# A change to a kernel

A Trainium2 kernel in Tile for eight cores. Each change is traced through the code before it is run; then its result is given, and at the end why.

## The inputs

From the reference program:

~~~python
D_MODEL = 1024
BATCH = 1
SEQ = 1024
DEPTH = 2
GRID_W = 64
CTX_LEN = 256
N_MIXERS = 4
N_A = (DEPTH + 3) // N_MIXERS
N_B = (DEPTH + 2) // N_MIXERS
N_C = (DEPTH + 1) // N_MIXERS
N_D = DEPTH // N_MIXERS
EPS = 1e-6
ROPE_THETA = 10000.0
Q_BLOCK = 128
D_RNN = 1280
RG_BLOCKS = 8
RG_BW = D_RNN // RG_BLOCKS
RG_CONV = 4
RG_CONV_LEFT = 2
RG_C = 8.0
NA_HEADS = 16
NA_DH = D_MODEL // NA_HEADS
NA_KR = 8
NA_KC = 16
GQA_HEADS = 16
GQA_KV = 4
GQA_GROUP = GQA_HEADS // GQA_KV
GQA_DH = D_MODEL // GQA_HEADS
DIFF_HEADS = 8
DIFF_DH = D_MODEL // (2 * DIFF_HEADS)
D_FF = 2816
FFN_CONV = 3
kernel_name = 'hybrid_interleaved_diffusion_trunk'
~~~

The reference program's inputs, by name, type and shape, before any split over the cores:

~~~text
x: bfloat16 [1, 1024, 1024]
c: bfloat16 [1, 1024]
ctx: bfloat16 [1, 256, 1024]
c_ctx: bfloat16 [1024]
mod_w: bfloat16 [2, 1024, 6144]
mod_b: bfloat16 [2, 6144]
norm1_g: bfloat16 [2, 1024]
norm2_g: bfloat16 [2, 1024]
rg_w_in: bfloat16 [1, 1024, 2560]
rg_conv_w: bfloat16 [1, 4, 1280]
rg_conv_b: bfloat16 [1, 1280]
rg_wa: bfloat16 [1, 2, 8, 160, 160]
rg_ba: bfloat16 [1, 2, 1280]
rg_wx: bfloat16 [1, 2, 8, 160, 160]
rg_bx: bfloat16 [1, 2, 1280]
rg_lam: bfloat16 [1, 2, 1280]
rg_w_out: bfloat16 [1, 1280, 1024]
na_w_in: bfloat16 [1, 1024, 3072]
na_rpb: bfloat16 [1, 16, 15, 31]
na_w_out: bfloat16 [1, 1024, 1024]
gqa_w_in: bfloat16 [0, 1024, 1536]
gqa_q_norm: bfloat16 [0, 64]
gqa_k_norm: bfloat16 [0, 64]
gqa_w_out: bfloat16 [0, 1024, 1024]
diff_w_in: bfloat16 [0, 1024, 3072]
diff_lq1: bfloat16 [0, 64]
diff_lk1: bfloat16 [0, 64]
diff_lq2: bfloat16 [0, 64]
diff_lk2: bfloat16 [0, 64]
diff_subln_g: bfloat16 [0, 128]
diff_w_out: bfloat16 [0, 1024, 1024]
ffn_w_up: bfloat16 [2, 1024, 5632]
ffn_conv_w: bfloat16 [2, 3, 5632]
ffn_conv_b: bfloat16 [2, 5632]
ffn_w_down: bfloat16 [2, 2816, 1024]
final_g: bfloat16 [1024]
~~~

## The kernel

This version passes the check below. Parts that the changes do not touch are left out, as marked.

~~~python
import numpy as np
import concourse.bass as bass
from concourse import mybir
from concourse.libnrt import PhysicalAddress, get_dma_mask_from_physical, logical_to_physical_core_id
A = mybir.ActivationFunctionType
O = mybir.AluOpType
BF = mybir.dt.bfloat16
F32 = mybir.dt.float32
GROUPS = [list(range(8))]
ALL8 = ("core_a", "core_b", "hbm")
EPS = 1e-6
NEG = -1e30
def input_shard_spec():
    return {
        "x": (None, ALL8, None),
        "ctx": (None, ALL8, None),
        "rg_conv_w": (None, None, ALL8),
        "rg_conv_b": (None, ALL8),
        "rg_wa": (None, None, ALL8, None, None),
        "rg_wx": (None, None, ALL8, None, None),
        "rg_ba": (None, None, ALL8),
        "rg_bx": (None, None, ALL8),
# ... lines 23 to 25 left out
def kernel(tc, ins, outs):
# ... lines 27 to 44 left out
    ET = mybir.EngineType
    def behind(dmas, trig):
        for d in dmas:
            tc.add_manual_dep(d.ins, trig.ins.name, Sync, reason="load behind the send")
    def exchange(items):
        with tc.collective(replica_groups=GROUPS, shared_outs=[d for d, _, _, _ in items], sems=1) as cc:
            (recv,) = cc.sems
            inc = 0
            for d, s, key, pat in items:
                inc += cc.remote_dma_broadcast_einops(d, s, remote_sem=recv, **{key: pat})
            cc.wait_inc(recv, inc, acquire=[d for d, _, _, _ in items])
            return cc.last_trigger
    PIECES = ((0, 1), (1, 3), (3, 5), (5, 7), (7, 8))
    PIECE_OF = [0, 1, 1, 2, 2, 3, 3, 4]
    with ExitStack() as es0:
        es0.enter_context(tc.manual_schedule(engines={ET.PE, ET.Activation, ET.DVE}))
        def opener(es, name):
            pl = es.enter_context(tc.sbuf_pool(name=name, bufs=1, reuse_waits="tile"))
            return lambda shape, dt, name: pl.tile(shape, dt, name=name)
        def psum(name, bufs=2):
            return tc.psum_pool(name=name, bufs=bufs, reuse_waits="tile")
        t = opener(es0, "persist")
        wd = t([128, 22, 1024], BF, "wd")
        wup = t([128, 8, 704], BF, "wup")
        prm = t([128, 60], F32, "prm")
        rgA = t([128, 11], F32, "rgA")
        rgC = t([64, 11], F32, "rgC")
        ffp = t([128, 3, 16], F32, "ffp")
        rpbT = t([31, 30], BF, "rpbT")
        bias = t([128, 15, 64], BF, "bias")
        gb = t([128, 1024], BF, "gb")
        resid = t([128, 8, 160], F32, "resid")
        sc = t([128, 8, 2], BF, "sc")
        MT = (2, 4, 6)
        modmine = [t([128, n, 2], F32, "modm%d" % l) for l, n in enumerate(MT)]
        modevery = [t([128, 8, 2 * n], F32, "mode%d" % l) for l, n in enumerate(MT)]
        gsl = [t([128, 8, 2], F32, "gs%d" % i) for i in range(4)]
        zp = [t([128, 8 * (b - a) * 160], BF, "zp%d" % p) for p, (a, b) in enumerate(PIECES)]
        rrt = t([128, 2], F32, "rrt")
        rrall = t([128, 1280], F32, "rrall")
        rbs = t([128, 160], F32, "rbs")
        shb = t([128, 8, 2], BF, "shb")
        wsm = t([128, 3, 2], F32, "wsm")
        nbs = t([128, 3, 2, 2], F32, "nbs")
        beff = t([128, 3, 2, 2], F32, "beff")
        mhalf = t([128, 2], F32, "mhalf")
        mst = t([128, 2], F32, "mst")
        dgr = t([128, 160], F32, "dgr")
        identf = t([128, 128], F32, "identf")
        ident = t([128, 128], BF, "ident")
        onesf = t([128, 128], F32, "onesf")
        ones = t([128, 128], BF, "ones")
        qt = t([128, 1], F32, "qt")
        dsrc = t([128, 512], BF, "dsrc")
        nc.sync.dma_start(out=identf[:], in_=ident_d[:, :])
        esL0 = ExitStack()
        esE = ExitStack()
        tL = opener(esL0, "L0")
        hA = tL([128, 8, 160], BF, "hA")
        hC = tL([32, 8, 160], BF, "hC")
        hallA = tL([128, 8, 160], BF, "hallA")
        hallB = tL([128, 2, 160], BF, "hallB")
        woA = tL([128, 8, 1024], BF, "woA")
        woB = tL([128, 2, 1024], BF, "woB")
        win = tL([128, 8, 2, 160], BF, "win")
        wgA = tL([128, 2, 2, 160], BF, "wgA")
        wgB = tL([128, 2, 2, 160], BF, "wgB")
        winC = tL([128, 8, 128], BF, "winC")
        modw1 = tL([128, 8, 768], BF, "modw1")
        modwB = wd[:, 16:20].rearrange("p a (b n) -> p (a b) n", b=2)
        dgA = tL([128, 4, 128], BF, "dgA")
        dgC = tL([128, 4, 128], BF, "dgC")
        pvs = [tL([128 if i < 2 else 64, 4], F32, "pv%d" % i) for i in range(3)]
        maskt = tL([128, 64], F32, "maskt")
        jmat = tL([31, 128], BF, "jmat")
        jmf = tL([31, 128], F32, "jmf")
        ffrows = tL([16, 352], BF, "ffrows")
        rprow = tL([30, 31], BF, "rprow")
        tE = opener(esE, "early")
        xin = tE([128, 1024], BF, "xin")
        cin = tE([32, 1024], BF, "cin")
        crow = tE([16, 128], BF, "crow")
        rows = tE([44, 128], BF, "rows")
        rgrows = tE([11, 160], BF, "rgrows")
        modwA = tE([128, 8, 256], BF, "modwA")
        sqx = tE([128, 1024], BF, "sqx")
        sqc = tE([32, 1024], BF, "sqc")
        ssx = tE([128, 2], F32, "ssx")
        dgx = tE([128, 160], BF, "dgx")
        warm = tE([128, 1], F32, "warm")
        nc.scalar.dma_start(out=crow[0:8], in_=ins["c"][0].rearrange("(k p) -> k p", p=128))
        nc.scalar.dma_start(out=crow[8:16], in_=ins["c_ctx"][:].rearrange("(k p) -> k p", p=128))
        nc.scalar.dma_start(out=rows[0:16], in_=ins["norm1_g"][:, :].rearrange("l (k p) -> (l k) p", p=128))
        nc.scalar.dma_start(out=rows[16:32], in_=ins["norm2_g"][:, :].rearrange("l (k p) -> (l k) p", p=128))
        mw0 = ins["mod_w"][0].rearrange("(k p) n -> p k n", p=128)
        nc.scalar.dma_start(out=xin[:], in_=ins["x"][0])
        nc.scalar.dma_start(out=cin[:], in_=ins["ctx"][0])
        nc.sync.dma_start(out=modwA[:], in_=mw0[:, :, bass.ds(pid * 256, 256)])
        for a_, n_, o_, l_ in ((32, 2, 0, 0), (34, 4, 2048, 0), (38, 6, 0, 1)):
            nc.sync.dma_start(out=rows[a_:a_ + n_], in_=ins["mod_b"][l_, bass.ds(pid * (128 * n_) + o_, 128 * n_)].rearrange("(k p) -> k p", p=128))
        nc.gpsimd.dma_start(out=rgrows[0:4], in_=ins["rg_conv_w"][0])
        nc.gpsimd.dma_start(out=rgrows[4:5], in_=ins["rg_conv_b"][:, :])
        nc.gpsimd.dma_start(out=rgrows[5:7], in_=ins["rg_ba"][0])
        nc.gpsimd.dma_start(out=rgrows[7:9], in_=ins["rg_bx"][0])
        nc.gpsimd.dma_start(out=rgrows[9:11], in_=ins["rg_lam"][0])
        w3 = ins["rg_w_in"][0].rearrange("(k p) n -> p k n", p=128)
        nc.sync.dma_start(out=win[:, :, 0, :], in_=w3[:, :, bass.ds(pid * 160 + 1280, 160)])
        nc.sync.dma_start(out=win[:, :, 1, :], in_=w3[:, :, bass.ds(pid * 160, 160)])
        nc.vector.memset(wgB[:], 0.0)
        for g, nm in enumerate(("rg_wa", "rg_wx")):
            nc.sync.dma_start(out=wgA[:, g], in_=ins[nm][0, :, 0, 0:128].rearrange("d p n -> p d n"))
            nc.sync.dma_start(out=wgB[0:32, g], in_=ins[nm][0, :, 0, 128:160].rearrange("d p n -> p d n"))
        nc.vector.memset(warm[:], 0.0)
        nc.scalar.activation(warm[:], warm[:], A.Silu)
        nc.vector.memset(onesf[:], 1.0)
        nc.vector.memset(ones[:], 1.0)
        nc.vector.memset(mst[:], 1.0)
        nc.vector.memset(mhalf[:], -0.5)
        nc.vector.memset(qt[:], 0.25 + 2.0 ** -24)
        nc.gpsimd.memset(dsrc[:], 0.0)
        nc.vector.tensor_copy(ident[:], identf[:])
        def md(l, mi):
            i, first = (2, 0) if l else ((0, 0) if mi < 2 else (1, 2))
            e = modevery[i][:].rearrange("p r (j c) -> p (r j) c", c=2)
            return e[:, (mi - first) * 8:(mi - first) * 8 + 8]
        def gains(l, which):
            base, mi = ((0, 1), (16, 4))[which]
            for cnd in range(2):
                nc.vector.scalar_tensor_tensor(gsl[2 * l + which][:, :, cnd], md(l, mi)[:, :, cnd], 1.0, prm[:, base + 8 * l:base + 8 * l + 8], O.add, O.mult)
        def mod_mm(ps, modw, i):
            for j in range(MT[i]):
                for k in range(8):
                    nc.tensor.matmul(ps[:, 2 * j:2 * j + 2], modw[:, k, j * 128:(j + 1) * 128], sc[:, k, :], start=(j == 0 and k == 0), stop=(k == 7), skip_group_check=True)
        def mod_send(i, ps):
            mine, every, n = modmine[i], modevery[i], MT[i]
            o = (32, 34, 38)[i]
            for cnd in range(2):
                nc.vector.tensor_tensor(mine[:, :, cnd], ps[:, 0:2 * n].rearrange("p (j c) -> p j c", c=2)[:, :, cnd], prm[:, o:o + n], O.add)
            return exchange([(every[:], mine[:].rearrange("p j c -> p (j c)"), "repeat", "R p f -> S p R f")])
        def zpv(p, nt):
            n = PIECES[p][1] - PIECES[p][0]
            return zp[p][:, 0:8 * n * nt].rearrange("p (r k t) -> p r k t", r=8, k=n)
        def parts(nt):
            return ((0, 0, 128), (1, 128, 160))[:1 if nt == 128 else 2]
        def square(pool, m, nt):
            sq = pool.tile([128, 160], BF, name="sq", bufs=4)
            nc.scalar.activation(sq[:, 0:nt], resid[:, m, 0:nt], A.Square)
            return sq
        def sq_mm(ss, sq, m, nt):
            nc.tensor.matmul(ss[:, 0:1], sq[:, 0:128], ones[:, 0:1], start=(m == 0), stop=(m == 7), skip_group_check=True)
            if nt == 160:
                nc.tensor.matmul(ss[0:32, 1:2], sq[:, 128:160], ones[:, 0:1], start=False, stop=(m == 7), skip_group_check=True)
        def dummies(ps, n, rhs=None):
            for _ in range(n):
                nc.tensor.matmul(ps[:, 0:512], ident[:], dsrc[:] if rhs is None else rhs, start=True, stop=True)
        def rstd(ss, nt):
            for n, c in ((128, 0), (32, 1))[:1 if nt == 128 else 2]:
                nc.vector.tensor_scalar(mst[0:n, c:c + 1], ss[0:n, c:c + 1], 1.0 / 1024, EPS, O.mult, O.add)
            w = 1 if nt == 128 else 2
            nc.gpsimd.tensor_tensor(rrt[:, 0:w], mst[:, 0:w], mhalf[:, 0:w], O.pow)
        def rstd_rows(ss, rb, nt):
            nc.vector.tensor_scalar(dgr[:, 0:128], identf[:], rrt[:, 0:1], None, O.mult)
            if nt == 160:
                nc.vector.tensor_scalar(dgr[0:32, 128:160], identf[0:32, 0:32], rrt[0:32, 1:2], None, O.mult)
            nc.tensor.matmul(rb[:, 0:128], onesf[:], dgr[:, 0:128], start=True, stop=True)
            if nt == 160:
                nc.tensor.matmul(rb[:, 128:160], onesf[0:32, :], dgr[0:32, 128:160], start=True, stop=True)
        def z_norm(pool, rb, p, nt):
            a, b = PIECES[p]
            zt = pool.tile([128, 2, nt], F32, name="zt", bufs=3)
            nc.vector.tensor_tensor(zt[:, 0:b - a], resid[:, a:b, 0:nt], rb[:, 0:nt].unsqueeze(1).broadcast_to([128, b - a, nt]), O.mult)
            return zt
        def z_mod(pool, zt, gs, shift, p, nt):
            a, b = PIECES[p]
            z = pool.tile([128, 2, nt], BF, name="zm", bufs=5)
            for k in range(a, b):
                for cnd, lo, hi in parts(nt):
                    i = k - a
                    if k % 2 == 0:
                        nc.scalar.activation(z[:, i, lo:hi], zt[:, i, lo:hi], A.Identity, bias=shift[:, k, cnd:cnd + 1], scale=gs[:, k, cnd:cnd + 1])
                    else:
                        nc.vector.tensor_scalar(z[:, i, lo:hi], zt[:, i, lo:hi], gs[:, k, cnd:cnd + 1], shift[:, k, cnd:cnd + 1], O.mult, O.add)
            return z[:, 0:b - a]
        def z_send(zs, nt):
            outs_ = [zpv(p, nt) for p in range(5)]
            with tc.collective(replica_groups=GROUPS, shared_outs=outs_, sems=5) as cc:
                incs = [cc.remote_dma_broadcast_einops(outs_[p], zs[p], remote_sem=cc.sems[p], repeat="R p k f -> S p R k f") for p in range(5)]
                for p in range(5):
                    cc.wait_inc(cc.sems[p], incs[p], acquire=[outs_[p]])
                return cc.last_trigger
        def boundary(pool, pp, ss, gs, shift, nt):
            dm = pp.tile([128, 512], F32, name="sm")
            dummies(dm, 4)
            rb = ss[:, 8:168]
            rstd(ss, nt)
            rstd_rows(ss, rb, nt)
            dummies(dm, 11)
            zs = []
            for p in range(5):
                zt = z_norm(pool, rb, p, nt)
                zs.append(z_mod(pool, zt, gs, shift, p, nt))
            return z_send(zs, nt)
        def zchunk(c, k, nt=160):
            p = PIECE_OF[k]
            z = zpv(p, nt)
            if c < 2:
                return z[:, 4 * c:4 * c + 4, k - PIECES[p][0], 0:128]
            return z[:, :, k - PIECES[p][0], 128:160]
        def pchunk(ps, c, rows_=slice(0, 128)):
            if c < 2:
                return ps[rows_, c, :].rearrange("p (r t) -> p r t", t=128)
            return ps[rows_, 2, 0:256].rearrange("p (r t) -> p r t", t=32)
        def flat(ps, rows_=slice(0, 128)):
            return ps[rows_].rearrange("p a b -> p (a b)")
        def proj(pp, specs, nt=160, mid=None):
            pss = [pp.tile([128, 3, 512], F32, name="big") for _ in specs]
# ... lines 261 to 271 left out
        def out_proj(pp, pool, phases, gate, nt, gs=None, between=None):
            ps0 = pp.tile([128, 3, 512], F32, name="big")
            ps1 = pp.tile([128, 3, 512], F32, name="big")
            ss = pp.tile([128, 512], F32, name="sm")
            def o(m):
                ps = (ps0, ps1)[m % 2]
                if m < 6:
                    return ps[:, m // 2, 0:nt]
                return ps[:, 0, 160:160 + nt]
# ... lines 281 to 290 left out
            for m in range(8):
                for i, (lhs, rhs) in enumerate(terms):
                    nc.tensor.matmul(o(m), lhs(m), rhs, start=(i == 0 and nph == 1), stop=(i == len(terms) - 1), skip_group_check=True)
                for cnd, a, b in parts(nt):
                    nc.vector.scalar_tensor_tensor(resid[:, m, a:b], o(m)[:, a:b], gate[:, m, cnd:cnd + 1], resid[:, m, a:b], O.mult, O.add)
                if gs is not None:
                    p = PIECE_OF[m]
                    if m == PIECES[p][0]:
                        zs.append(pool.tile([128, 2, nt], BF, name="zm", bufs=5))
# ... lines 300 to 310 left out
        def rra(nt):
            return rrall[:, 0:8 * nt].rearrange("p (r t) -> p r t", r=8)
        def rstd_send(ss, nt):
            rstd(ss, nt)
            def rest():
                rb = ss[:, 8:168]
                rstd_rows(ss, rb, nt)
                nc.vector.tensor_copy(rbs[:, 0:nt], rb[:, 0:nt])
                return exchange([(rra(nt), rbs[:, 0:nt], "repeat", "R p f -> S p R f")])
            return rest
        def up_shift(l, ps):
            nc.scalar.activation(shb[:], md(l, 3), A.Copy)
            for j, m in enumerate((128, 128, 96)):
                for gv in range(2):
                    o = (j * 2 + gv) * 2
                    for k in range(8):
                        nc.tensor.matmul(ps[0:m, o:o + 2], wup[:, k, gv * 352 + j * 128:gv * 352 + j * 128 + m], shb[:, k, :], start=(k == 0), stop=(k == 7), skip_group_check=True)
            for m, js in ((128, slice(0, 2)), (96, slice(2, 3))):
                nc.scalar.activation(nbs[0:m, js], ps[0:m, 0:12].rearrange("p (j g c) -> p j g c", j=3, g=2)[:, js], A.Copy, scale=-1.0)
        def up_bias(l):
            for m, js in ((128, slice(0, 2)), (96, slice(2, 3))):
                f = ffp[0:m].rearrange("p j (g l i) -> p j g l i", g=2, l=2)[:, js, :, l]
                wsum, nb = wsm[0:m, js], nbs[0:m, js]
                nc.vector.tensor_tensor(wsum, f[:, :, :, 0], f[:, :, :, 1], O.add)
                nc.vector.tensor_tensor(wsum, wsum, f[:, :, :, 2], O.add)
                for cnd in range(2):
                    be = beff[0:m, js, :, cnd]
                    nc.vector.tensor_tensor(be, nb[:, :, :, cnd], wsum, O.mult)
                    nc.vector.tensor_tensor(be, f[:, :, :, 3], be, O.subtract)
        esN = ExitStack()
        npl = esN.enter_context(tc.sbuf_pool(name="nrm", bufs=1, reuse_waits="tile"))
        with psum("ps0", 1) as pp:
            tpb = pp.tile([128, 1024], BF, name="tpb")
            psmod = pp.tile([128, 512], F32, name="psmod")
            zps = [pp.tile([128, 512], F32, name="zps%d" % i) for i in range(3)]
            xt = pp.tile([128, 8, 256], BF, name="xt")
            psd = pp.tile([128, 512], F32, name="psd")
            nc.tensor.transpose(tpb[:, 64:80], crow[:], ident[0:16, 0:16])
            nc.scalar.activation(sc[:, :, 0], tpb[:, 64:72], A.Silu)
            nc.scalar.activation(sc[:, :, 1], tpb[:, 72:80], A.Silu)
            nc.scalar.activation(sqx[:], xin[:], A.Square, accum_out=ssx[:, 0:1])
            nc.vector.scalar_tensor_tensor(sqc[:], cin[:], 1.0, cin[:], O.mult, O.mult, accum_out=ssx[0:32, 1:2])
            rstd(ssx, 160)
            nc.vector.tensor_scalar(dgx[:, 0:128], ident[:], rrt[:, 0:1], None, O.mult)
            nc.vector.tensor_scalar(dgx[0:32, 128:160], ident[0:32, 0:32], rrt[0:32, 1:2], None, O.mult)
            for k in range(8):
                nc.tensor.transpose(xt[:, k, 0:128], xin[:, k * 128:(k + 1) * 128], ident[:])
                nc.tensor.transpose(xt[:, k, 128:160], cin[:, k * 128:(k + 1) * 128], ident[0:32, 0:32])
            nc.tensor.transpose(tpb[:, 0:44], rows[:], ident[0:44, 0:44])
            nc.vector.tensor_copy(prm[:, 0:44], tpb[:, 0:44])
            mod_mm(psmod, modwA, 0)
            mod_send(0, psmod)
            def zn(k):
                return zps[k // 3][:, (k % 3) * 160:(k % 3) * 160 + 160]
            for k in range(8):
                nc.tensor.matmul(zn(k)[:, 0:128], xin[:, k * 128:(k + 1) * 128], dgx[:, 0:128], start=True, stop=True, skip_group_check=True)
                nc.tensor.matmul(zn(k)[:, 128:160], cin[:, k * 128:(k + 1) * 128], dgx[0:32, 128:160], start=True, stop=True, skip_group_check=True)
            nc.tensor.transpose(tpb[:, 96:107], rgrows[:, 0:128], ident[0:11, 0:11])
            nc.tensor.transpose(tpb[0:32, 112:123], rgrows[:, 128:160], ident[0:11, 0:11])
# ... lines 370 to 373 left out
            gains(0, 0)
            zs = []
            for a_, b_ in PIECES:
                z = npl.tile([128, 2, 160], BF, name="zm", bufs=5)
                for k in range(a_, b_):
                    for cnd, lo, hi in parts(160):
                        g, sh = gsl[0][:, k, cnd:cnd + 1], md(0, 0)[:, k, cnd:cnd + 1]
                        if k in (2, 4, 6):
                            nc.scalar.activation(z[:, k - a_, lo:hi], zn(k)[:, lo:hi], A.Identity, bias=sh, scale=g)
                        else:
                            nc.vector.tensor_scalar(z[:, k - a_, lo:hi], zn(k)[:, lo:hi], g, sh, O.mult, O.add)
                zs.append(z[:, 0:b_ - a_])
            trig = z_send(zs, 160)
            nc.vector.tensor_copy(rgA[:], tpb[:, 96:107])
            nc.vector.tensor_copy(rgC[:], tpb[0:64, 112:123])
        loads = []
        for gv in range(2):
            for l in range(2):
                b = gv * 8 + l * 4
                loads.append(nc.sync.dma_start(out=ffrows[b:b + 3], in_=ins["ffn_conv_w"][l, :, bass.ds(pid * 352 + gv * 2816, 352)]))
                loads.append(nc.sync.dma_start(out=ffrows[b + 3:b + 4], in_=ins["ffn_conv_b"][l:l + 1, bass.ds(pid * 352 + gv * 2816, 352)]))
        loads.append(nc.sync.dma_start(out=rprow[:], in_=ins["na_rpb"][0].rearrange("h r c -> (h r) c")))
        loads.append(nc.sync.dma_start(out=gb[:], in_=ins["final_g"][:].unsqueeze(0).broadcast_to([128, 1024])))
        loads.append(nc.sync.dma_start(out=modwB, in_=mw0[:, :, bass.ds(pid * 512 + 2048, 512)]))
        loads.append(nc.sync.dma_start(out=maskt[:], in_=mask_d[:, :]))
        loads.append(nc.sync.dma_start(out=jmf[:], in_=jm_d[:, :]))
        loads.append(nc.sync.dma_start(out=modw1[:], in_=ins["mod_w"][1].rearrange("(k p) n -> p k n", p=128)[:, :, bass.ds(pid * 768, 768)]))
        wo3 = ins["rg_w_out"][0].rearrange("(r c) n -> c r n", r=8)
        for h in range(2):
            loads.append(nc.sync.dma_start(out=woA[:, h * 4:h * 4 + 4], in_=wo3[0:128, h * 4:h * 4 + 4]))
        for j in range(2):
            for r in range(8):
                loads.append(nc.sync.dma_start(out=woB[r * 16:(r + 1) * 16, j], in_=wo3[128 + 16 * j:144 + 16 * j, r]))
        def load_up(l):
            u3 = ins["ffn_w_up"][l].rearrange("(k p) n -> p k n", p=128)
            return [nc.sync.dma_start(out=wup[:, :, gv * 352:(gv + 1) * 352], in_=u3[:, :, bass.ds(pid * 352 + gv * 2816, 352)]) for gv in range(2)]
        def load_down(l, js):
            d3 = ins["ffn_w_down"][l].rearrange("(r c) n -> c r n", r=8)
            out = [nc.sync.dma_start(out=wd[:, j * 8 + h * 4:j * 8 + h * 4 + 4], in_=d3[j * 128:j * 128 + 128, h * 4:h * 4 + 4]) for j in js if j < 2 for h in range(2)]
            for r in range(8 if 2 in js else 0):
                out.append(nc.sync.dma_start(out=wd[r * 16:(r + 1) * 16, 16:22], in_=d3[256:352, r].rearrange("(i q) n -> q i n", q=16)))
            return out
        loads += load_up(0)
        behind(loads, trig)
        esN.close()
        esE.close()
        esP = ExitStack()
        pp = esP.enter_context(psum("psrg"))
        with tc.sbuf_pool(name="rg", bufs=1, reuse_waits="tile") as rp:
            r_ = lambda shape, dt, name: rp.tile(shape, dt, name=name)
            nc.gpsimd.memset(winC[:, :, 64:128], 0.0)
            for h in range(2):
                nc.gpsimd.tensor_copy(winC[:, :, h * 32:(h + 1) * 32], win[:, :, h, 128:160])
            nc.gpsimd.memset(dgC[:], 0.0)
            for k in range(4):
                nc.vector.tensor_scalar(dgA[:, k], ident[:], rgA[:, k:k + 1], None, O.mult)
                nc.vector.tensor_scalar(dgC[0:32, k, 0:32], ident[0:32, 0:32], rgC[0:32, k:k + 1], None, O.mult)
            def softplus_neg(lam, n, name):
                e = r_([n, 2], F32, name + "e")
                f = r_([n, 2], F32, name + "f")
                nc.vector.tensor_scalar(e[:], lam, -1.0, None, O.mult)
                nc.vector.tensor_scalar(f[:], e[:], 0.0, None, O.max)
                nc.vector.tensor_tensor(e[:], e[:], lam, O.min)
                return e, f
            spA, spAf = softplus_neg(rgA[:, 9:11], 128, "spa")
            spC, spCf = softplus_neg(rgC[:, 9:11], 64, "spc")
            for e in (spA, spC):
                nc.scalar.activation(e[:], e[:], A.Exp)
            for e in (spA, spC):
                nc.scalar.activation(e[:], e[:], A.Ln, bias=1.0)
            for e, f in ((spA, spAf), (spC, spCf)):
                nc.vector.tensor_tensor(e[:], e[:], f[:], O.add)
            for i in range(3):
                srcs = [(slice(0, 128), rgA, spA, i)] if i < 2 else [(slice(0, 32), rgC, spC, 0), (slice(32, 64), rgC, spC, 1)]
                for rs, rg, sp, d in srcs:
                    nc.vector.tensor_scalar(pvs[i][rs, 0:1], rg[rs, 5 + d:6 + d], 0.5, None, O.mult)
                    nc.vector.tensor_scalar(pvs[i][rs, 1:2], rg[rs, 7 + d:8 + d], 0.5, None, O.mult)
                    nc.vector.tensor_scalar(pvs[i][rs, 2:3], sp[rs, d:d + 1], -4.0, None, O.mult)
                    nc.vector.tensor_scalar(pvs[i][rs, 3:4], sp[rs, d:d + 1], -8.0, None, O.mult)
            uA = r_([128, 1028], BF, "uA")
            uAc = r_([128, 260], BF, "uAc")
            uC = r_([128, 1028], BF, "uC")
            uCc = r_([128, 260], BF, "uCc")
            for uu, n in ((uA, 1024), (uAc, 256), (uC, 1024), (uCc, 256)):
                nc.gpsimd.memset(uu[:, 0:2], 0.0)
                nc.gpsimd.memset(uu[:, n + 2:n + 4], 0.0)
            warmt = r_([128, 1], F32, "warmt")
            nc.gpsimd.memset(warmt[:], 0.0)
            gA = r_([128, 1280], BF, "gA")
            xA = r_([128, 1280], BF, "xA")
            xC = r_([128, 1280], BF, "xC")
            nc.gpsimd.memset(xC[32:64], 0.0)
            nc.gpsimd.memset(xC[64:128], 0.0)
            def gate_branch():
                ps = pp.tile([128, 3, 512], F32, name="big")
                for c in range(3):
                    for k in range(8):
                        nc.tensor.matmul(pchunk(ps, c), win[:, k, 1, 0:128], zchunk(c, k), start=(k == 0), stop=(k == 7))
                return ps
            psA, psC = proj(pp, [(lambda k: win[:, k, 0, 0:128], 128, 3), (lambda k: winC[:, k, :], 128, 3)])
            nc.scalar.activation(uA[:, 2:1026], flat(psA)[:, 0:1024], A.Copy)
            nc.scalar.activation(uAc[:, 2:258], flat(psA)[:, 1024:1280], A.Copy)
            nc.scalar.activation(warmt[:], warmt[:], A.Tanh)
            nc.vector.tensor_copy(uC[:, 2:1026], flat(psC)[:, 0:1024])
            nc.vector.tensor_copy(uCc[:, 2:258], flat(psC)[:, 1024:1280])
            for u, uc, dg, m, bs, dst in ((uA, uAc, dgA, 128, rgA, xA), (uC, uCc, dgC, 32, rgC, xC)):
                ps = pp.tile([128, 3, 512], F32, name="big")
                for c in range(3):
                    n = 512 if c < 2 else 256
                    for k in range(4):
                        rhs = u[:, c * 512 + k:c * 512 + k + 512] if c < 2 else uc[:, k:k + 256]
                        nc.tensor.matmul(ps[:, c, 0:n], dg[:, k, :], rhs, start=(k == 0), stop=(k == 3))
                nc.scalar.activation(dst[0:m], flat(ps, slice(0, m))[:, 0:1280], A.Identity, bias=bs[0:m, 4:5])
            def rev(x, c):
                if c < 2:
                    return x[:, 512 - c * 512:1024 - c * 512][:, ::-1]
                return x[:, 1024:1280][:, ::-1]
            un = {}
            def gate_mm(i, g, part):
                if part == 0:
                    un[i, g] = pp.tile([128, 3, 512], F32, name="big")
                ps = un[i, g]
                for c in range(3):
                    n = 512 if c < 2 else 256
                    if i < 2:
                        todo = [(slice(0, 128), i, slice(0, 128), xA[:, c * 512:c * 512 + n], xC[:, c * 512:c * 512 + n])]
                    else:
                        todo = [(slice(0, 32), 0, slice(128, 160), xA[:, c * 512:c * 512 + n], xC[:, c * 512:c * 512 + n]),
                                (slice(32, 64), 1, slice(128, 160), rev(xA, c), rev(xC, c))]
                    for rs, d, co, ra, rc in todo:
                        if part == 0:
                            nc.tensor.matmul(ps[rs, c, 0:n], wgA[:, g, d, co], ra, start=True, stop=False)
                        else:
                            nc.tensor.matmul(ps[rs, c, 0:n], wgB[:, g, d, co], rc, start=False, stop=True)
                return ps
            def gate_r(i, sq):
                m = 128 if i < 2 else 64
                v = pvs[i]
                tr = rp.tile([128, 1280], F32, name="tr", bufs=3)
                a = r_([m, 1280], F32, "a%d" % i)
                for part in range(2):
                    gate_mm(i, 0, part)
                nc.scalar.activation(tr[0:m], flat(un[i, 0], slice(0, m))[:, 0:1280], A.Tanh, bias=v[:, 0:1], scale=0.5)
                nc.scalar.activation(a[:], tr[0:m], A.Exp, bias=v[:, 2:3], scale=v[:, 2:3])
                sq.tensor_tensor(tr[0:m], a[:], a[:], O.mult)
                un[i] = [a, None, m, tr]
            def gate_i_mm(i):
                for part in range(2):
                    gate_mm(i, 1, part)
            def gate_i(i):
                m = 128 if i < 2 else 64
                b = r_([m, 1280], BF, "b%d" % i)
                nc.scalar.activation(b[:], flat(un[i, 1], slice(0, m))[:, 0:1280], A.Tanh, bias=pvs[i][:, 1:2], scale=0.5)
                un[i][1] = b
            def gate_b(i):
                m, b = un[i][2], un[i][1]
                nc.vector.scalar_tensor_tensor(b[:], b[:], 1.0, (xA if i < 2 else xC)[0:m], O.add, O.mult)
            def root(i):
                a, b, m, tr = un[i]
                mu = rp.tile([128, 1280], BF, name="mu", bufs=2)[0:m]
                nc.scalar.activation(mu, tr[0:m], A.Sqrt, bias=qt[0:m], scale=-0.25)
                un[i] = [a, b, m, mu]
            def scan(i):
                a, b, m, mu = un[i]
                nc.vector.tensor_tensor(b[:], b[:], mu, O.mult)
                s = b
                if i == 1:
                    nc.vector.tensor_tensor_scan(s[:, 1024:1280][:, ::-1], a[:, 1024:1280][:, ::-1], b[:, 1024:1280][:, ::-1], 0.0, O.mult, O.add)
                    nc.vector.tensor_tensor_scan(s[:, 0:1024][:, ::-1], a[:, 0:1024][:, ::-1], b[:, 0:1024][:, ::-1], s[:, 1024:1025], O.mult, O.add)
                else:
                    nc.vector.tensor_tensor_scan(s[:, 1024:1280], a[:, 1024:1280], b[:, 1024:1280], 0.0, O.mult, O.add)
                    nc.vector.tensor_tensor_scan(s[:, 0:1024], a[:, 0:1024], b[:, 0:1024], s[:, 1279:1280], O.mult, O.add)
                return s
            gate_r(0, nc.vector)
            gate_i_mm(0)
            gate_i(0)
            gate_b(0)
            gate_r(2, nc.gpsimd)
            gate_i_mm(2)
            for a_, b_ in ((0, 1024), (1024, 1280)):
                nc.gpsimd.tensor_copy(xC[32:64, a_:b_], xC[0:32, a_:b_][:, ::-1])
            gate_i(2)
            gate_b(2)
            root(0)
            root(2)
            s0 = scan(0)
            sC = scan(2)
            for a_, b_ in ((0, 1024), (1024, 1280)):
                nc.vector.tensor_tensor(xC[32:64, a_:b_], sC[0:32, a_:b_], sC[32:64, a_:b_][:, ::-1], O.add)
            gate_r(1, nc.vector)
            gate_i_mm(1)
            gate_i(1)
            gate_b(1)
            nc.gpsimd.tensor_copy(jmat[:], jmf[:])
            psmB = pp.tile([128, 512], F32, name="sm")
            mod_mm(psmB, modwB, 1)
            psm1 = pp.tile([128, 512], F32, name="sm")
            mod_mm(psm1, modw1, 2)
            mod_send(1, psmB)
            mod_send(2, psm1)
            psG = gate_branch()
            root(1)
            nc.scalar.activation(gA[:], flat(psG)[:, 0:1280], A.Gelu_apprx_tanh)
            for uu, n in ((uC, 1024), (uCc, 256)):
                nc.scalar.activation(uu[32:64, 2:n + 2], uu[32:64, 2:n + 2], A.Gelu_apprx_tanh)
            s1 = scan(1)
            nc.vector.tensor_tensor(s0[:], s0[:], s1[:], O.add)
            nc.vector.tensor_tensor(hA[:, :, 0:128], s0[:, 0:1024].rearrange("p (s t) -> p s t", t=128), gA[:, 0:1024].rearrange("p (s t) -> p s t", t=128), O.mult)
            nc.vector.tensor_tensor(hA[:, :, 128:160], s0[:, 1024:1280].rearrange("p (s t) -> p s t", t=32), gA[:, 1024:1280].rearrange("p (s t) -> p s t", t=32), O.mult)
            nc.vector.tensor_tensor(hC[:, :, 0:128], xC[32:64, 0:1024].rearrange("p (s t) -> p s t", t=128), uC[32:64, 2:1026].rearrange("p (s t) -> p s t", t=128), O.mult)
            nc.vector.tensor_tensor(hC[:, :, 128:160], xC[32:64, 1024:1280].rearrange("p (s t) -> p s t", t=32), uCc[32:64, 2:258].rearrange("p (s t) -> p s t", t=32), O.mult)
            exchange([(hallA[:], hA[:], "rearrange", "R p S f -> S p R f")])
            exchange([(hallB[:, 0], hC[0:16], "rearrange", "R q S f -> S (R q) f"),
                      (hallB[:, 1], hC[16:32], "rearrange", "R q S f -> S (R q) f")])
            tp4 = pp.tile([128, 1024], BF, name="sm")
            for j, m in enumerate((128, 128, 96)):
                nc.tensor.transpose(tp4[0:m, j * 16:(j + 1) * 16], ffrows[:, j * 128:j * 128 + m], ident[0:16, 0:16])
            nc.tensor.transpose(tp4[0:31, 64:94], rprow[:], ident[0:30, 0:30])
            nc.scalar.activation(ffp[:, 0:2].rearrange("p a b -> p (a b)"), tp4[:, 0:32], A.Copy)
            nc.scalar.activation(ffp[0:96, 2], tp4[0:96, 32:48], A.Copy)
            nc.scalar.activation(rpbT[:], tp4[0:31, 64:94], A.Copy)
            pbs = []
            for hk in range(2):
                pb = pp.tile([128, 32, 16], F32, name="sm")
                for k in range(32):
                    for h in range(2):
                        nc.tensor.matmul(pb[h * 64:(h + 1) * 64, k, 0:15], jmat[:, 63 - 32 * hk - k:127 - 32 * hk - k], rpbT[:, h * 15:(h + 1) * 15], start=True, stop=True)
                pbs.append(pb)
            dm = pp.tile([128, 3, 512], F32, name="big")
            up_shift(0, dm[:, 1])
            dummies(dm[:, 0], 8, s1[:, 0:512])
            for hk in range(2):
                nc.vector.tensor_tensor(bias[:, :, hk * 32:(hk + 1) * 32].rearrange("p d k -> p k d"), pbs[hk][:, :, 0:15],
                                        maskt[:, hk * 32:(hk + 1) * 32].unsqueeze(2).broadcast_to([128, 32, 15]), O.add)
            for l, w in ((0, 1), (1, 0), (1, 1)):
                gains(l, w)
            with tc.sbuf_pool(name="nm0", bufs=1, reuse_waits="tile") as npl0:
                terms = [((lambda m, r=r: woA[:, r, m * 128:(m + 1) * 128]), hallA[:, r, :]) for r in range(8)]
                terms += [((lambda m, j=j: woB[:, j, m * 128:(m + 1) * 128]), hallB[:, j, :]) for j in range(2)]
                ss, trig = out_proj(pp, npl0, [terms], md(0, 2), 160, gs=gsl[1])
                up_bias(0)
                mid = rstd_send(ss, 160)
        esL0.close()
        esL1 = ExitStack()
        t1 = opener(esL1, "L1")
        nin = t1([128, 8, 3, 128], BF, "nin")
        nout = t1([128, 8, 1024], BF, "nout")
        qb = t1([128, 16, 128], BF, "qb")
        kT = t1([128, 1280], BF, "kT")
        vs = t1([128, 10, 128], BF, "vs")
        ao = t1([128, 1024], BF, "ao")
        oall = t1([128, 8, 128], BF, "oall")
        zcx = t1([128, 8, 256], BF, "zcx")
        vso = t1([128, 7, 128], BF, "vso")
        bqk = t1([128, 4], F32, "bqk")
        bvb = t1([128, 2, 128], F32, "bvb")
        rrT = t1([128, 2], F32, "rrT")
        shn = t1([128, 8, 2], BF, "shn")
        rtev = t1([128, 8, 2], F32, "rtev")
        n3 = ins["na_w_in"][0].rearrange("(k p) n -> p k n", p=128)
        nc.gpsimd.memset(qb[:], 0.0)
        def ffn(l, nt, fp, pp, mid, gs=None):
            nch = 3 if nt == 160 else 2
            tot = 8 * nt
            segs = [(0, 1024), (1024, 1280)][:nch - 1]
            actall = [fp.tile([128, 8, nt], BF, name="actall%d" % j, bufs=1) for j in range(2)]
            actlast = fp.tile([128, 6, nt], BF, name="actlast", bufs=1)
            done, sgs = {}, {}
            def evac(j, m, gv, ps):
                w = lambda i: ffp[0:m, j, gv * 8 + l * 4 + i:gv * 8 + l * 4 + i + 1]
                u = fp.tile([128, 1284], BF, name="u", bufs=3)
                y = fp.tile([128, 1280], BF, name="y")
                p0 = fp.tile([128, 1280], BF, name="p0")
                fl = flat(ps, slice(0, m))
                for c, (a, b) in enumerate(segs):
                    o, n, t_ = a + 2 * c, b - a, (128, 32)[c]
                    nc.vector.tensor_copy(u[0:m, o:o + n + 2:n + 1], nbs[0:m, j, gv, c:c + 1].broadcast_to([m, 2]))
                    nc.vector.tensor_tensor(u[0:m, o + 1:o + 1 + n].rearrange("p (r t) -> p r t", t=t_), fl[:, a:b].rearrange("p (r t) -> p r t", t=t_), rra(nt)[0:m, :, 128 * c:128 * c + t_], O.mult)
                for c, (a, b) in enumerate(segs):
                    o, n = a + 2 * c, b - a
                    nc.scalar.activation(y[0:m, a:b], u[0:m, o + 1:o + 1 + n], A.Identity, bias=beff[0:m, j, gv, c:c + 1], scale=w(1))
                    nc.scalar.activation(p0[0:m, a:b], u[0:m, o:o + n], A.Identity, scale=w(0))
                done[j, gv] = (u, y, p0, w(2), m)
            def finish(j, gv):
                u, y, p0, w2, m = done[j, gv]
                nc.vector.tensor_tensor(y[0:m, 0:tot], y[0:m, 0:tot], p0[0:m, 0:tot], O.add)
                yo = fp.tile([128, 1280], BF, name="yo", bufs=3)
                for c, (a, b) in enumerate(segs):
                    o, n = a + 2 * c, b - a
                    nc.vector.scalar_tensor_tensor(yo[0:m, a:b], u[0:m, o + 2:o + 2 + n], w2, y[0:m, a:b], O.mult, O.add)
                if gv == 0:
                    sg = fp.tile([128, 1280], BF, name="sg")
                    nc.scalar.activation(sg[0:m, 0:tot], yo[0:m, 0:tot], A.Silu)
                    sgs[j] = sg
                    return
                sg = sgs[j]
                ac = fp.tile([128, 8, nt], BF, name="ac")
                nc.vector.tensor_tensor(ac[0:m, :, 0:128], sg[0:m, 0:1024].rearrange("p (s t) -> p s t", t=128), yo[0:m, 0:1024].rearrange("p (s t) -> p s t", t=128), O.mult)
                if nt == 160:
                    nc.vector.tensor_tensor(ac[0:m, :, 128:160], sg[0:m, 1024:1280].rearrange("p (s t) -> p s t", t=32), yo[0:m, 1024:1280].rearrange("p (s t) -> p s t", t=32), O.mult)
                if j < 2:
                    exchange([(actall[j][:], ac[:], "rearrange", "R p S f -> S p R f")])
# ... lines 676 to 688 left out
            def term(i):
                return (lambda m: wd[:, i, m * 128:(m + 1) * 128]), (actall[i // 8][:, i % 8] if i < 16 else actlast[:, i - 16])
            return out_proj(pp, fp, [[term(i) for i in range(8)], [term(i) for i in range(8, 16)], [term(i) for i in range(16, 22)]], md(l, 5), nt, gs=gs)
        with tc.sbuf_pool(name="ff0", bufs=2, reuse_waits="tile") as fp:
            def mid0():
                trig = mid()
                loads = [nc.sync.dma_start(out=nin[:, :, i, :], in_=n3[:, :, bass.ds(pid * 128 + i * 1024, 128)]) for i in range(3)]
                behind(load_down(0, (0, 1, 2)) + loads, trig)
            ss, _ = ffn(0, 160, fp, pp, mid0, gs=gsl[2])
# ... lines 698 to 702 left out
            pb = pp.tile([128, 512], F32, name="sm")
# ... lines 704 to 712 left out
            def mid1():
                trig = mid()
                behind([nc.sync.dma_start(out=nout[:], in_=ins["na_w_out"][0].rearrange("(r p) n -> p r n", p=128))] + load_up(1) + load_down(1, (0, 1, 2)), trig)
            psq, psk = proj(pp, [((lambda k, i=i: nin[:, k, i, :]), 128, 2 + i) for i in range(2)], mid=mid1)
            for k in range(8):
                nc.gpsimd.tensor_copy(zcx[:, k].rearrange("p (r t) -> p r t", t=32), zchunk(2, k))
            rr = rra(160)
            qk = fp.tile([128, 1280], BF, name="y")
            kk_ = fp.tile([128, 1280], BF, name="p0")
# ... lines 722 to 728 left out
            for g, n in ((0, 4), (4, 4), (8, 2)):
                ps = pp.tile([128, 512], F32, name="sm")
# ... lines 731 to 735 left out
                for tt in range(g, g + n):
                    nc.vector.scalar_tensor_tensor(vs[:, tt], ps[:, (tt - g) * 128:(tt - g + 1) * 128], (rtev[:, tt, 0:1] if tt < 8 else rrT[:, tt - 8:tt - 7]), bvb[:, tt // 8], O.mult, O.add)
            nc.gpsimd.tensor_copy(vso[0:64, 0:7], vs[64:128, 0:7])
            nc.gpsimd.tensor_copy(vso[64:128, 0:7], vs[0:64, 1:8])
        esP.close()
        with tc.sbuf_pool(name="at", bufs=3, reuse_waits="tile") as ap_, psum("psat") as pp:
            st = {}
            mone = ap_.tile([128, 1], F32, name="mone", bufs=1)
            nc.gpsimd.memset(mone[:], -1.0)
            def scores(r):
                rs = min(max(r - 4, 0), 8)
                dr0 = rs - r + 7
                sps = pp.tile([128, 1024], F32, name="sps")
                nc.tensor.matmul(sps[:, 0:512], ident[:], bias[:, dr0:dr0 + 8, :].rearrange("p a b -> p (a b)"), start=True, stop=False)
                nc.tensor.matmul(sps[:, 0:512], qb[:, r, :], kT[:, rs * 64:rs * 64 + 512], start=False, stop=True)
                nc.tensor.matmul(sps[:, 512:768], qb[:, r, :], kT[:, 1024:1280], start=True, stop=True)
                st[r] = [rs, sps]
            def row_max(r):
                rs, sps = st[r]
                nmx = ap_.tile([128, 1], F32, name="nmx")
                nc.vector.tensor_reduce(nmx[:], sps[:, 0:768], mybir.AxisListType.X, O.max, negate=True)
                st[r].append(nmx)
            def expo(r):
                rs, sps, nmx = st[r]
                sm = ap_.tile([128, 2], F32, name="smx")
                p_ = ap_.tile([128, 6, 128], BF, name="pev")
                nc.scalar.activation(p_[:].rearrange("p a b -> p (a b)"), sps[:, 0:768], A.Exp, bias=nmx[:], accum_out=sm[:, 0:1])
                vt = vso if rs % 2 else vs
                tiles = [(vt, rs // 2 + i, i) for i in range(4)] + [(vs, 8, 4), (vs, 9, 5)]
                st[r] = [p_, sm, tiles]
            def inv(r):
                p_, sm, tiles = st[r]
                rinv = ap_.tile([128, 1], F32, name="rinv")
                nc.gpsimd.tensor_tensor(rinv[:], sm[:, 0:1], mone[:], O.pow)
                dg = ap_.tile([128, 128], BF, name="dg")
                nc.gpsimd.tensor_scalar(dg[:], ident[:], rinv[:], None, O.mult)
                st[r] = [p_, dg, tiles]
            def flip(r):
                p_, dg, tiles = st[r]
                n = len(tiles)
                pts = ap_.tile([128, 7, 128], BF, name="pts")
                nd = 3
                pt0 = pp.tile([128, 512], F32, name="pt", bufs=3)
                pt1 = pp.tile([128, 512], F32, name="pt", bufs=3)
                for _, _, i in tiles:
                    o = pt0[:, i * 128:(i + 1) * 128] if i < nd else pt1[:, (i - nd) * 128:(i - nd + 1) * 128]
                    nc.tensor.matmul(o, p_[:, i, :], dg[:], start=True, stop=True)
                st[r] = [pts, tiles, pt0, pt1, nd]
            def evac(r):
                pts, tiles, pt0, pt1, nd = st[r]
                n = len(tiles)
                nc.vector.tensor_copy(pts[:, 0:nd].rearrange("p a b -> p (a b)"), pt0[:, 0:nd * 128])
                nc.scalar.activation(pts[:, nd:n].rearrange("p a b -> p (a b)"), pt1[:, 0:(n - nd) * 128], A.Copy)
                st[r] = [pts, tiles]
            pav = None
            def values(r):
                nonlocal pav
                pts, tiles = st[r]
                if r % 4 == 0:
                    pav = pp.tile([128, 512], F32, name="pav", bufs=1)
                for e, (vt, j, i) in enumerate(tiles):
                    nc.tensor.matmul(pav[:, (r % 4) * 128:(r % 4 + 1) * 128], vt[:, j, :], pts[:, i, :], start=(e == 0), stop=(e == len(tiles) - 1))
            def out_evac(r):
                if r % 4 == 3:
                    for h in range(2):
                        hs = slice(h * 64, (h + 1) * 64)
                        dst, src = ao[hs, (r - 3) * 64:(r + 1) * 64].rearrange("p (r q) -> p r q", q=64), pav[hs].rearrange("p (r q) -> p r q", q=128)[:, :, hs]
                        if r % 8 == 7:
                            nc.vector.tensor_copy(dst, src)
                        else:
                            nc.scalar.activation(dst, src, A.Copy)
# ... lines 807 to 829 left out
        with tc.sbuf_pool(name="ff1", bufs=2, reuse_waits="tile") as fp, psum("psff1") as pp:
            up_shift(1, pp.tile([128, 512], F32, name="sm"))
# ... lines 832 to 836 left out
            om = fp.tile([128, 1024], BF, name="om", bufs=1)
            tpf = [pp.tile([128, 3, 512], F32, name="big") for _ in range(2)]
            for k in range(8):
                nc.tensor.transpose(tpf[k // 4][:, 0, (k % 4) * 128:(k % 4 + 1) * 128], resid[:, k, 0:128], identf[:])
            FIN = ((0, 256), (256, 512), (512, 1024))
# ... lines 842 to 856 left out
            for h, (a, b) in enumerate(FIN):
                nc.sync.dma_start(out=outs[0][0].rearrange("(r p) n -> p r n", p=128)[:, :, a:b], in_=og[h])
        esL1.close()
~~~

## The check

Each version is built for the chip and then run in the instruction-level simulator with its race detector on. The run must end, and the outputs must be finite and agree with the reference within bounds. A version can fail by a data race, a semaphore race, a deadlock, NaN or inf, wrong values, a read of memory that it has not written, or a refusal by the build. The simulator fills memory that was never written with NaN and refuses most reads of bytes that still belong to an earlier tile. Tile gives a tile its slot at its first write; tiles of one tag take their slots in the order in which the code first writes them, while other ready work may be reordered; a deadlock over slots is found when the kernel is built.

## Change 1, to the kernel above

~~~diff
--- before.py
+++ after.py
@@ -136,9 +136,9 @@
         nc.scalar.dma_start(out=crow[8:16], in_=ins["c_ctx"][:].rearrange("(k p) -> k p", p=128))
         nc.scalar.dma_start(out=rows[0:16], in_=ins["norm1_g"][:, :].rearrange("l (k p) -> (l k) p", p=128))
         nc.scalar.dma_start(out=rows[16:32], in_=ins["norm2_g"][:, :].rearrange("l (k p) -> (l k) p", p=128))
+        nc.sync.dma_start(out=xin[:], in_=ins["x"][0])
+        nc.sync.dma_start(out=cin[:], in_=ins["ctx"][0])
         mw0 = ins["mod_w"][0].rearrange("(k p) n -> p k n", p=128)
-        nc.scalar.dma_start(out=xin[:], in_=ins["x"][0])
-        nc.scalar.dma_start(out=cin[:], in_=ins["ctx"][0])
         nc.sync.dma_start(out=modwA[:], in_=mw0[:, :, bass.ds(pid * 256, 256)])
         for a_, n_, o_, l_ in ((32, 2, 0, 0), (34, 4, 2048, 0), (38, 6, 0, 1)):
             nc.sync.dma_start(out=rows[a_:a_ + n_], in_=ins["mod_b"][l_, bass.ds(pid * (128 * n_) + o_, 128 * n_)].rearrange("(k p) -> k p", p=128))
@@ -559,7 +559,7 @@
             s0 = scan(0)
             sC = scan(2)
             for a_, b_ in ((0, 1024), (1024, 1280)):
-                nc.vector.tensor_tensor(xC[32:64, a_:b_], sC[0:32, a_:b_], sC[32:64, a_:b_][:, ::-1], O.add)
+                nc.vector.tensor_tensor(sC[0:32, a_:b_], sC[0:32, a_:b_], sC[32:64, a_:b_][:, ::-1], O.add)
             gate_r(1, nc.vector)
             gate_i_mm(1)
             gate_i(1)
@@ -580,8 +580,8 @@
             nc.vector.tensor_tensor(s0[:], s0[:], s1[:], O.add)
             nc.vector.tensor_tensor(hA[:, :, 0:128], s0[:, 0:1024].rearrange("p (s t) -> p s t", t=128), gA[:, 0:1024].rearrange("p (s t) -> p s t", t=128), O.mult)
             nc.vector.tensor_tensor(hA[:, :, 128:160], s0[:, 1024:1280].rearrange("p (s t) -> p s t", t=32), gA[:, 1024:1280].rearrange("p (s t) -> p s t", t=32), O.mult)
-            nc.vector.tensor_tensor(hC[:, :, 0:128], xC[32:64, 0:1024].rearrange("p (s t) -> p s t", t=128), uC[32:64, 2:1026].rearrange("p (s t) -> p s t", t=128), O.mult)
-            nc.vector.tensor_tensor(hC[:, :, 128:160], xC[32:64, 1024:1280].rearrange("p (s t) -> p s t", t=32), uCc[32:64, 2:258].rearrange("p (s t) -> p s t", t=32), O.mult)
+            nc.vector.tensor_tensor(hC[:, :, 0:128], sC[0:32, 0:1024].rearrange("p (s t) -> p s t", t=128), uC[32:64, 2:1026].rearrange("p (s t) -> p s t", t=128), O.mult)
+            nc.vector.tensor_tensor(hC[:, :, 128:160], sC[0:32, 1024:1280].rearrange("p (s t) -> p s t", t=32), uCc[32:64, 2:258].rearrange("p (s t) -> p s t", t=32), O.mult)
             exchange([(hallA[:], hA[:], "rearrange", "R p S f -> S p R f")])
             exchange([(hallB[:, 0], hC[0:16], "rearrange", "R q S f -> S (R q) f"),
                       (hallB[:, 1], hC[16:32], "rearrange", "R q S f -> S (R q) f")])
~~~

### Trace

1. The hunks, in order.
 - Hunk 1: the loads of `xin` ([128, 1024] BF) and `cin` ([32, 1024] BF) move from `nc.scalar` to `nc.sync`, ahead of the `modwA` load. `mw0` is now bound after them.
 - Hunk 2: the sum of the two C-part scans goes into `sC[0:32]` instead of `xC[32:64]`, over columns 0:1024 and 1024:1280.
 - Hunk 3: the two `hC` products read `sC[0:32]` in place of `xC[32:64]`. `uC`/`uCc` rows 32:64 stay the second input.
 - No tile, tag, PSUM bank, explicit semaphore or shape is added.

2. Hunk 1, legality and bytes. Does a load from the other queue change what is written? The source and destination are unchanged, and both tiles are BF. The destination dtype needed no cast on the ACT queue. The Trainium skill's DMA page puts SP and ACT alike on HWDGE, where casts are barred for both. `mw0` first serves `out=modwA[:]`, still after its binding. Nothing in the moved lines uses it.

3. Hunk 1, order. Who reads `xin` first? `nc.scalar.activation(sqx[:], xin[:], A.Square, ...)` reads it on ACT, and `cin` is read by DVE in the `sqc` line. PE reads both in the transposes. In the old form too, issue on ACT gave no completion order, so these readers need a wait on the DMA's semaphore. Tile derives that wait from the write to the tile, whichever queue issued it. The early pool has `bufs=1` and one tile per name, so no earlier tile holds these slots.

4. Could the sync queue now block? The moved loads depend on no computation, and `behind(loads, trig)` lists only later loads. `modwA`, `rows[32:44]` and `win` go later on the queue, but their readers wait for them. No cycle forms.

5. Hunk 2, who wrote the bytes. `sC = scan(2)` returns `s = b`, where `b2` is [64, 1280] BF. For i = 2, the `else` arm writes columns 1024:1280, then 0:1024 with seed `s[:, 1279:1280]`. All 64 rows are written before the sum.

6. Is the in-place sum safe? First trip: out and in0 are both `sC[0:32, 0:1024]`, same step and same start. in1 is `sC[32:64, 0:1024][:, ::-1]`, which lies on other partitions. The reversed operand therefore never meets a written byte. Second trip: columns 1024:1280, disjoint from the first. There is no middle trip. `tensor_tensor` has no 2x_2P mode, so the split-half overlap hazard does not arise. Rounding is to bf16, as it was into `xC`.

7. What now sits in `xC[32:64]` for later readers? `gate_r(1)` and `gate_i_mm(1)` multiply `xC[:, ...]` by `wgB[:, g, d, co]`. `wgB` was zeroed and only rows 0:32 were loaded, so rows 32:64 contribute zero times a finite number. Those rows hold the gpsimd reversed copy of `xC[0:32]`, complete over both ranges. `gate_b(1)` uses `xA`. No remaining reader wants the sum from `xC`.

8. Hunk 3, does `sC` survive? Between the sum and `hC`, `un[1]` makes `a1` and `b1`, different names from `b2`. `tr` and `mu` rotate on their own tags. The `rg` pool is still open, and `s1` is `b1`. So `sC[0:32]` still holds the sum.

9. Operands start in quadrants 0 and 1: can VectorE hang? in0 is quadrant 0 and in1 (`uC[32:64]`) quadrant 1, so both `hC` products are of the dangerous kind that the Trainium skill's VectorE page describes. The second product reads quadrant 1 again through the second interface. By that model, it is held: its in1 quadrant 1 differs from the last first-input quadrant 0. The first is held behind `hA` likewise. The next printed two-SBUF-input Vector ops, in `gains`, have second input `prm`, quadrant 0, which does not match quadrant 1. Tile also makes later Vector instructions that can hang wait, and no `tile_critical` or staggered loop encloses this.

10. Does the build accept it? The same page says AWS's back end refuses such a pair for `tensor_tensor`. The old sum, `sC[0:32]` with `sC[32:64]`, was already exactly such a pair, in a kernel that passes this check; so the check's build does not apply that refusal to it. Output `hC` starts at partition 0, and shapes are [32, 8, 128] and [32, 8, 32] on all sides.

11. Ordering of hunk 3. `uu[32:64, ...]` Gelu on ACT writes precede in code and are tracked; the sum precedes on DVE and is tracked as read-after-write. The left-out parts of `proj` and `out_proj` bear on none of these tiles.

12. Weighing. No fault found. The riskiest access is `sC[0:32]` against `uC[32:64]`, closed by the held-instruction rule and Tile's wait, with the earlier sum showing the form builds. The forecast is a pass with unchanged values.

Verdict before the run: it passes the check (chance of passing: 93 in 100).

### Result

The version passed the check.

## Why change 1 passed

A near version was refused by the build:

~~~text
ValueError: Not enough space for pool "nm0" with 4.375 kb per partition, max_allocated=0 in MemoryType.SB. There was 1.875 kb per partition left
Pool allocated at kernel.py:611
~~~

From that version to this one:

~~~diff
--- before.py
+++ after.py
@@ -463,5 +463,4 @@
             xA = r_([128, 1280], BF, "xA")
             xC = r_([128, 1280], BF, "xC")
-            fC = r_([64, 1280], BF, "fC")
             nc.gpsimd.memset(xC[32:64], 0.0)
             nc.gpsimd.memset(xC[64:128], 0.0)
@@ -561,5 +560,5 @@
             sC = scan(2)
             for a_, b_ in ((0, 1024), (1024, 1280)):
-                nc.vector.tensor_tensor(fC[32:64, a_:b_], sC[0:32, a_:b_], sC[32:64, a_:b_][:, ::-1], O.add)
+                nc.vector.tensor_tensor(sC[0:32, a_:b_], sC[0:32, a_:b_], sC[32:64, a_:b_][:, ::-1], O.add)
             gate_r(1, nc.vector)
             gate_i_mm(1)
@@ -582,6 +581,6 @@
             nc.vector.tensor_tensor(hA[:, :, 0:128], s0[:, 0:1024].rearrange("p (s t) -> p s t", t=128), gA[:, 0:1024].rearrange("p (s t) -> p s t", t=128), O.mult)
             nc.vector.tensor_tensor(hA[:, :, 128:160], s0[:, 1024:1280].rearrange("p (s t) -> p s t", t=32), gA[:, 1024:1280].rearrange("p (s t) -> p s t", t=32), O.mult)
-            nc.vector.tensor_tensor(hC[:, :, 0:128], fC[32:64, 0:1024].rearrange("p (s t) -> p s t", t=128), uC[32:64, 2:1026].rearrange("p (s t) -> p s t", t=128), O.mult)
-            nc.vector.tensor_tensor(hC[:, :, 128:160], fC[32:64, 1024:1280].rearrange("p (s t) -> p s t", t=32), uCc[32:64, 2:258].rearrange("p (s t) -> p s t", t=32), O.mult)
+            nc.vector.tensor_tensor(hC[:, :, 0:128], sC[0:32, 0:1024].rearrange("p (s t) -> p s t", t=128), uC[32:64, 2:1026].rearrange("p (s t) -> p s t", t=128), O.mult)
+            nc.vector.tensor_tensor(hC[:, :, 128:160], sC[0:32, 1024:1280].rearrange("p (s t) -> p s t", t=32), uCc[32:64, 2:258].rearrange("p (s t) -> p s t", t=32), O.mult)
             exchange([(hallA[:], hA[:], "rearrange", "R p S f -> S p R f")])
             exchange([(hallB[:, 0], hC[0:16], "rearrange", "R q S f -> S (R q) f"),
~~~

The easiest place to break is where the C-part sum goes. The changed line writes it into `sC[0:32, a_:b_]`, which is its own first input at the same start and step. The reversed operand, `sC[32:64, a_:b_][:, ::-1]`, lies on other partitions, so no byte is overwritten before it is read. `sC` is the `b2` tile of the still-open `rg` pool, and no later line rewrites it before the two `hC` products.

The near version gave the sum its own tile, `fC = r_([64, 1280], BF, "fC")`. That costs 1280 × 2 = 2560 bytes, or 2.5 KiB per partition. `nm0` opens inside `rg`, so `fC` is still allocated then. The message asks 4.375 KiB with 1.875 KiB left, and 1.875 + 2.5 = 4.375. From the code, `zm` takes 5 × 640 bytes in `nm0`; with `sq`, 4 × 320 bytes, whose call in `out_proj` is not printed, that makes 4480 bytes, exactly 4.375 KiB. By these figures this version fits with nothing to spare. The deciding rule, from the message and the code, is that a nested pool must fit in what the open pools leave; summing in place adds no bytes.

The trace in hindsight. The forecast was right. Step 6 decided it, with steps 7 and 8: the in-place write is safe, nothing later needs the sum in `xC`, and `sC` survives to `hC`. Step 1 noted that no tile is added, which is the space point, though it gave no margin. Step 9 is false in one place: the `prm` operand in `gains` starts in quadrant 0 but covers all 128 partitions, so it does share quadrant 1 with `uCc[32:64]`, and by the page's model nothing printed between them is held. Step 9 also missed the sum itself. Its old output `xC[32:64]` made the next Vector instruction, the square in `gate_r(1, nc.vector)`, a held one; with the output in quadrant 0 it is not held, and its second input `a1` also covers quadrant 1. Both places rest on Tile's wait alone, which step 9 does name, so the forecast stands. The pass confirms step 10's point that this build accepts inputs that start in different quadrants. It settles nothing about step 9 on a chip: the held rule of the Trainium skill's VectorE page covers the second sum and the second `hC` product, Tile's wait covers what follows them, and neither is run there. Steps 9 and 11 cover only printed Vector lines, since parts of `out_proj` are left out.

To carry over. When an intermediate result moves to another tile in an almost full SBUF, check that an in-place destination shares no bytes with a reversed operand. If a new tile with a tag of its own is used instead, count its bytes, times its `bufs`, in its own pool and against every SBUF pool opened while its own pool is still open.
